# A change to a kernel

A Trainium2 kernel in raw Bass. Each change is traced through the code before it is run; then its result is given, and at the end why.

## The inputs

From the reference program:

~~~python
D_MODEL = 1024
BATCH = 1
SEQ = 256
DEPTH = 1
DEC_BATCH = 1
DEC_SEQ = 512
PAST_LEN = 128
GRID_W = 64
D_MIX = D_MODEL
D_ATTN = D_MIX // 2
D_CONV = D_MIX - D_ATTN
HEAD_DIM = 64
N_HEADS = D_ATTN // HEAD_DIM
NA_ROWS_MAX = 8
NA_COLS = 16
CONV_WIDTH = 31
N_GROUPS = 4
EXPERTS_PER_GROUP = 8
N_EXPERTS = N_GROUPS * EXPERTS_PER_GROUP
TOP_K = 2
D_EXPERT = D_MODEL // 2
MOE_BLOCK = 128
EPS = 1e-6
D_IN = 3 * D_ATTN + 2 * D_CONV
kernel_name = 'hymba_natten_conformer_hmoe_encoder'
_drawn_inputs = setup_inputs
def setup_inputs(seed: int = 0) -> dict:
    key = jax.random.key(seed)
    ks = jax.random.split(key, 24)
    f32 = jnp.float32
    nrm = lambda k, s, sc: jax.random.normal(k, s, f32) * sc
    return {
        'x_prompt': nrm(ks[0], (BATCH, SEQ, D_MODEL), 1.0),
        'x_sample': nrm(ks[1], (DEC_BATCH, DEC_SEQ, D_MODEL), 1.0),
        'norm1_g': 1.0 + nrm(ks[2], (DEPTH, D_MODEL), 0.02),
        'w_in': nrm(ks[3], (DEPTH, D_MODEL, D_IN), D_MODEL ** -0.5),
        'rpb': nrm(ks[4], (DEPTH, N_HEADS, 2 * NA_ROWS_MAX - 1, 2 * NA_COLS - 1), 0.1),
        'attn_out_g': 1.0 + nrm(ks[5], (DEPTH, D_ATTN), 0.02),
        'conv_w': nrm(ks[6], (DEPTH, CONV_WIDTH, D_CONV), CONV_WIDTH ** -0.5),
        'conv_b': nrm(ks[7], (DEPTH, D_CONV), 0.02),
        'conv_ln_g': 1.0 + nrm(ks[8], (DEPTH, D_CONV), 0.02),
        'conv_ln_b': nrm(ks[9], (DEPTH, D_CONV), 0.02),
        'conv_out_g': 1.0 + nrm(ks[10], (DEPTH, D_CONV), 0.02),
        'w_out': nrm(ks[11], (DEPTH, D_MIX, D_MODEL), D_MIX ** -0.5),
        'norm2_g': 1.0 + nrm(ks[12], (DEPTH, D_MODEL), 0.02),
        'w_group': nrm(ks[13], (DEPTH, D_MODEL, N_GROUPS), D_MODEL ** -0.5),
        'b_group': nrm(ks[14], (DEPTH, N_GROUPS), 0.01),
        'w_expert': nrm(ks[15], (DEPTH, N_GROUPS, D_MODEL, EXPERTS_PER_GROUP), D_MODEL ** -0.5),
        'b_expert': nrm(ks[16], (DEPTH, N_GROUPS, EXPERTS_PER_GROUP), 0.01),
        'w_e_gate': nrm(ks[17], (DEPTH, N_EXPERTS, D_MODEL, D_EXPERT), D_MODEL ** -0.5),
        'w_e_up': nrm(ks[18], (DEPTH, N_EXPERTS, D_MODEL, D_EXPERT), D_MODEL ** -0.5),
        'w_e_down': nrm(ks[19], (DEPTH, N_EXPERTS, D_EXPERT, D_MODEL), D_EXPERT ** -0.5),
        'final_g': 1.0 + nrm(ks[20], (D_MODEL,), 0.02),
    }
def setup_inputs(seed=0):
    import zlib
    import numpy as np
    out = dict(_drawn_inputs(seed))
    spreads = {}
    factors = {'conv_ln_g': 2.76,
     'conv_out_g': 2.671,
     'b_group': 15.766,
     'b_expert': 15.764,
     'final_g': 8.711,
     'attn_out_g': 4.898,
     'conv_ln_b': 5.516,
     'norm2_g': 3.916}
    for name, (base, spread) in spreads.items():
        noise = np.random.default_rng([zlib.crc32(name.encode()), seed]).standard_normal(out[name].shape)
        drawn = base * np.exp(spread * noise) if base else spread * noise
        out[name] = __import__('jax').numpy.asarray(drawn.astype(out[name].dtype))
    for name, factor in factors.items():
        out[name] = (out[name] * factor).astype(out[name].dtype)
    return out
~~~

## The kernel

This version passes the check below. Parts that the changes do not touch are left out, as marked.

~~~python
from contextlib import ExitStack
import numpy as np
import concourse.bass as bass
from concourse import mybir
ALU = mybir.AluOpType
ACT = mybir.ActivationFunctionType
F32 = mybir.dt.float32
F32R = mybir.dt.float32r
I32 = mybir.dt.int32
U32 = mybir.dt.uint32
AX = mybir.AxisListType
P = 128
D = 1024
KD = D // P
GRID = 64
LS, LP = 512, 256
T = LS + LP
NT = T // P
NTS = LS // P
SAMPLE, PROMPT = slice(0, LS), slice(LS, T)
RS, RP = LS // GRID, LP // GRID
H, DH = 8, 64
# ... lines 23 to 25 left out
HALO = TAPS // 2
# ... lines 27 to 36 left out
G, EG = 4, 8
# ... lines 38 to 40 left out
BLK = 64
MAXB = 2 * T // BLK + E
NR = G + E
# ... lines 44 to 48 left out
NB = MAXB + 2
# ... lines 50 to 53 left out
VARIANTS = [(RS, 16, 0, 0, 32), (RS, 16, 16, 8, 32), (RS, 16, 48, 32, 32), (RP, 32, 0, 0, 64), (RP, 32, 32, 0, 64)]
NV = len(VARIANTS)
VARIANT_OF = [0, 1, 1, 2, 3, 4]
KEY_COLUMNS_AT = [0, 8, 24, 32]
# ... lines 58 to 60 left out
STRIP_AT = [sum(STRIP_SIZE[:i]) for i in range(NV)]
STRIPS = sum(STRIP_SIZE)
# ... lines 63 to 73 stand in the diff
X_BACK = (0, 1, 3, 4, 2, 5)
W_OUT_FROM, W_OUT_AT = (0, 1, 1, 0), (0, 2, 1, 0)
# ... lines 76 to 78 left out
OUT_BANK = [(0, 1, 5)[s % 3] if s < HALF else (7, 2, 3)[s % 3] for s in range(len(OUT))]
# ... lines 80 to 82 left out
def run_column(run):
    (kind, i), sub = CHUNKS[run // 2], run % 2
    if kind == "conv":
        return 3 * DA + P * i + (0 if sub else D - DA)
    if kind == "qk":
# ... lines 88 to 118 stand in the diff
        work[name] = (COST[name[0]] if cost is None else cost, {d for d in after if d is not None})
    def in_line(name, after, cost=None, line=None):
        key = line or name[0]
        add(name, list(after) + [before.get(key)], cost)
        before[key] = name
    groups = list(GROUP_AT)
    for n, (c, g) in enumerate(groups):
        kind, i = CHUNKS[c]
        for q in range(parts_of(c, g)):
            after = []
# ... lines 129 to 138 stand in the diff
        elif kind == "conv":
            in_line(("out", c, g), [done] + ([("glu", CHUNKS.index(("conv", i - 1)), 2 + g)] if i else []), (0.5, 0.3)[g % 2])
        elif kind == "qk":
# ... lines 142 to 144 left out
    last_group = ("win", len(CHUNKS) - 1, 3, 1)
    for run in range(RUNS):
        if run >= 2:
            in_line(("load", run), [("lo", run - 2)])
# ... lines 149 to 154 stand in the diff
    for h in range(H):
        in_line(("rawl", h), [("raws",)] if h < 4 else [("sh", NT * (h // 2 - 1) - 1)])
        in_line(("bias", h), [("rawl", h)])
    for i in range(JC):
        c = CHUNKS.index(("conv", i))
        for k, (what, _) in enumerate(FIR):
# ... lines 161 to 214 left out
    for s, (n, t) in enumerate(OUT):
        after = [("wlo", n)]
# ... lines 217 to 224 left out
        in_line(("px", s), [("po", s)] + ([("rootc",)] if s == 0 else [("roota",)] if s == HALF else [])
                + ([("xload", X_BACK.index(t) // 4)] if n == 0 else []))
        if n == OUT_CHUNKS - 1:
            in_line(("sq2", t), [("px", s)] + ([("tch", t - 1)] if t == NT - 1 else []))
            in_line(("root2", t), [("sq2", t)])
# ... lines 230 to 243 stand in the diff
def plan():
    work = parts()
    number = {name: n for n, name in enumerate(work)}
    missing = {name: len(after) for name, (_, after) in work.items()}
    followers = {}
    for name, (_, after) in work.items():
        for d in after:
# ... lines 251 to 257 stand in the diff
        ready[engine][name] = at
    for name in work:
        if not missing[name]:
            release(name)
    while len(order) < len(work):
        now, engine = min((max(free[e], min(waiting.values())), e) for e, waiting in ready.items() if waiting)
# ... lines 264 to 276 left out
                release(other)
    return order
# ... lines 279 to 285 stand in the diff
GROUP_AT = accumulation_groups()
ORDER = plan()
ZERO_AFTER = {k: n for n, k in enumerate([k for k in GROUP_AT if k[0] >= ZERO_FROM][:ZERO_TILES])}
# ... lines 289 to 303 left out
def run_freed(run):
    c, sub = divmod(run, 2)
    return GROUP_AT[c, NT - 1 if CHUNKS[c][0] == "v" else 2 * sub + 1] + 1
def encoder(nc, x_prompt, x_sample, norm1, w_in, rpb, vectors, w_out, norm2, router_w, router_b,
            w_gate, w_up, w_down, final_g, y_prompt, y_sample):
    strips = nc.dram_tensor("strips", (H, STRIPS), F32, kind="Internal").ap()
    h_rows = nc.dram_tensor("h_rows", (2 * T, D // 2), F32, kind="Internal").ap()
    results = nc.dram_tensor("results", (4 * T, D // 2), F32, kind="Internal").ap()
    h_whole, results_whole = (a.rearrange("(r s) d -> r (s d)", s=2) for a in (h_rows, results))
    def rows_of(x_p, x_s, t):
        if t < NTS:
            n = P // RS
            return x_s[0].rearrange("(r c) d -> c r d", c=GRID)[n * t:n * t + n]
        n = P // RP
        return x_p[0].rearrange("(r c) d -> c r d", c=GRID)[n * (t - NTS):n * (t - NTS) + n]
    with ExitStack() as ctx:
        def sb(name, shape, dt=F32):
            return ctx.enter_context(nc.sbuf_tensor(name, shape, dt))
        def sem(name):
            return ctx.enter_context(nc.semaphore(name))
# ... lines 324 to 352 left out
        with ExitStack() as middle:
            conv_hi = middle.enter_context(nc.sbuf_tensor("conv_hi", [P, JC, T], F32R))[:]
            middle.enter_context(nc.sbuf_tensor("between", [P, 2 * ZW + FW - JC * T], F32))
            conv_lo = middle.enter_context(nc.sbuf_tensor("conv_lo", [P, JC, T], F32R))[:]
# ... lines 357 to 369 left out
        bias = mid[:, o:].rearrange("p (b v n) -> p b v n", b=4, v=NV)
        n1 = mid[:, o + 2 * NV * 256:o + 2 * NV * 256 + D]
        attn_sq = mid[:, o:o + 3 * T].rearrange("p (b n) -> p b n", b=3)
        h2 = mid[:, 0:NT * D].rearrange("p (t d) -> p t d", t=NT)
        x2T = mid[:, NT * D:NT * D + 2 * D].rearrange("p (b k n) -> p b k n", b=2, k=KD)
# ... lines 375 to 380 left out
        taken_at = [(slot2_gu if t < 4 else slot2_dn)[:, 2 * (t % 4) * D:2 * (t % 4 + 1) * D].rearrange("p (j d) -> p j d", j=2)
                    for t in range(NT)]
        FH = F // 2
# ... lines 384 to 396 left out
        sig = scr[:, 2048:2048 + T]
        n2 = sb("n2", [P, D])
# ... lines 399 to 404 stand in the diff
        n2_column = sb("n2_column", [P, KD])
        ident = sb("ident", [P, P])
        tri = sb("tri", [P, P])
        ones = sb("ones", [P, P])
# ... lines 409 to 414 left out
        ssc = sb("ssc", [P, NT]); rc = sb("rc", [P, NT])
# ... lines 416 to 436 left out
        before = after(SLOTS8 * E)
# ... lines 438 to 449 left out
        lane = sb("lane", [P, P]); tile_at = sb("tile_at", [P, NT]); block_row = sb("block_row", [P, NB]); token = sb("token", [P, 2 * NT])
# ... lines 451 to 465 left out
        gate_of = [sb(f"gate_of{q}", [P, 1]) for q in range(2)]
# ... lines 467 to 475 stand in the diff
        hhi_done = sem("hhi_done")
# ... lines 477 to 479 left out
        win_done = sem("win_done")
        copy_done = sem("copy_done")
        sig_ready, z_done, conv_done = sem("sig_ready"), sem("z_done"), sem("conv_done")
        bias_ready, zero_out, ssc_ready = sem("bias_ready"), sem("zero_out"), sem("ssc_ready")
# ... lines 484 to 490 left out
        mean_done, xc_done, xsq_done, var_done, ssl_ready, rootl, rows_done, zn_done, silu_done = (
            sem("mean_done"), sem("xc_done"), sem("xsq_done"), sem("var_done"), sem("ssl_ready"), sem("rootl"),
            sem("rows_done"), sem("zn_done"), sem("silu_done"))
        asq_added, xsq_added, csq_added = sem("asq_added"), sem("xsq_added"), sem("csq_added")
        csq_done, ssc_done, ssa_done, rootc, roota = (
            sem("csq_done"), sem("ssc_done"), sem("ssa_done"), sem("rootc"), sem("roota"))
        ahi_done, a_done, chi_done, c_done = sem("ahi_done"), sem("a_done"), sem("chi_done"), sem("c_done")
        ohi_done, osplit_done = sem("ohi_done"), sem("osplit_done")
# ... lines 499 to 507 stand in the diff
        up_in = [[sem(f"up_in{s}{q}") for q in range(2)] for s in range(SLOTS)]
# ... lines 509 to 513 left out
        xb_copied = sem("xb_copied")
# ... lines 515 to 521 stand in the diff
        sqf, rootf, fin_done, out_done = sem("sqf"), sem("rootf"), sem("fin_done"), sem("out_done")
        block = ctx.enter_context(nc.Block())
        def columns(g):
            return g // 2, (slice(LS, T) if g % 2 else slice(0, LS)), (LP if g % 2 else LS)
# ... lines 526 to 531 left out
        def in_rows(a, t):
            return a.rearrange("p (r c) -> p r c", r=RS if t < NTS else RP)
        def logits(pe, t):
# ... lines 535 to 544 stand in the diff
                if run >= 2:
                    sp.wait_ge(split_done, run - 1)
# ... lines 547 to 556 stand in the diff
            load_win(3)
            sp.dma_start(wr[:], router_w.rearrange("p (k n) -> p k n", k=KD)).then_inc(small_in, 16)
            sp.dma_start(n2_column[:], bass.AP(norm2.tensor, 0, [[1, P], [P, KD]]), allow_slow_non_contiguous=True).then_inc(small_in, 16)
            sp.dma_start(br[:], bass.AP(router_b.tensor, 0, [[0, P], [1, NR]])).then_inc(small_in, 16)
            sp.dma_start(n2[:], bass.AP(norm2.tensor, 0, [[0, P], [1, D]])).then_inc(norms_in, 16)
            def load_raw(h):
                for v, (R, nq, q0, k0, nk) in enumerate(VARIANTS):
                    src = bass.AP(strips.tensor, h * STRIPS + STRIP_AT[v] + (R - 1) * nk,
                                  [[STRIP_ROWS[v] * nk, nq], [-nk, R], [1, R * nk]])
                    sp.dma_start(bias[:, h % 4, v, :], src).then_inc(raw_in[h % 4], 16)
            def load_w_out(n):
                freed, count = ((split_done, RUNS), (win_done, len(GROUP_AT)), (osplit_done, 2), (osplit_done, 1))[n]
                sp.wait_ge(freed, count)
                part, cols = n // 2, slice(n % 2 * OUT_COLS, (n % 2 + 1) * OUT_COLS)
# ... lines 571 to 577 stand in the diff
                elif what == "raws":
# ... lines 579 to 599 left out
            def load(e, landed, to, w, ks):
# ... lines 601 to 605 left out
            def load_some(e, s, first, end):
                for l in list(in_order(s))[first:end]:
                    load(e, *l)
# ... lines 609 to 625 left out
            for l in early[0]:
                load(0, *l)
# ... lines 628 to 645 stand in the diff
                    load_expert(i, s)
# ... lines 647 to 649 left out
            rest = sp.value_load(table[0:1, 3 * E + 1:3 * E + 2], min_val=2, max_val=3)
            sp.wait_ge(y_out[1], 16 * (pairs + 2))
# ... lines 652 to 658 stand in the diff
            sp.wait_ge(out_done, 16 * NT)
        @block.gpsimd
        def _(pool):
            n_link = [0]
            def link(ins):
                n_link[0] += 1
                ins.then_inc(pch, 1)
                pool.wait_ge(pch, n_link[0])
# ... lines 667 to 673 left out
            nc.gpsimd.memset(ones[:], 1.0).then_inc(consts, 1)
# ... lines 675 to 739 left out
            def load_rows(b, q):
                nc.gpsimd.tensor_copy(idx_of[q][:], row_idx[:, bass.ds(b, 1)]).then_inc(idx_copied, 1)
# ... lines 742 to 744 left out
            def fetch(q):
                pool.indirect_dma_start(
                    out=xb2[q], out_offset=None, in_=h_rows,
                    in_offset=bass.IndirectOffsetOnAxis(ap=idx_of[q][:], axis=0),
                    bounds_check=2 * T - 1, oob_is_err=False).then_inc(xb_in[q], 16)
            def gate_column(b, q):
                nc.gpsimd.tensor_copy(gate_of[q][:], row_gates[:, bass.ds(b, 1)]).then_inc(gate_copied, 1)
            def store_rows(b, q):
                pool.wait_ge(y_evac, b + 2)
                pool.sem_inc(pool_passed, 1)
                nc.gpsimd.tensor_copy(to_of[q][:], idx[:, bass.ds(b, 1)]).then_inc(to_copied, 1)
                pool.wait_ge(to_copied, b + 1)
                pool.sem_inc(pool_passed, 1)
                pool.indirect_dma_start(
# ... lines 759 to 765 stand in the diff
            pool.wait_ge(table_ready, 1)
            pairs = pool.value_load(table[0:1, 3 * E:3 * E + 1], min_val=(E - 7) // 2, max_val=MAXPAIRS)
            rest = pool.value_load(table[0:1, 3 * E + 1:3 * E + 2], min_val=2, max_val=3)
# ... lines 769 to 801 left out
            nc.gpsimd.tensor_copy(late_token[:], row_tokens[:, bass.ds(2 * pairs + rest + 4, 1)]).then_inc(late_copied, 1)
            store_rows(2 * pairs + rest + 3, 0)
            pool.wait_ge(gate_copied, 2 * pairs + rest + 5)
            pool.sem_inc(pool_passed, 1)
            pool.wait_ge(y_out[1], 16 * (pairs + 2))
            pool.wait_ge(y_out[0], 16 * (pairs + rest + 2))
# ... lines 808 to 813 left out
        def _(pe):
            pe.wait_ge(consts, CONSTS)
            def turn_h(t):
# ... lines 817 to 819 left out
                for k in range(KD):
# ... lines 821 to 828 stand in the diff
                if q == 0:
# ... lines 830 to 835 left out
                if n == 0:
                    pe.wait_ge(h_ready, 2 * q + 2)
                    some = slice(2 * P * q, 2 * P * (q + 1))
                    for k in range(KD):
                        for m, (hi_w, hi_h) in enumerate(HI_LO):
                            mm = pe.matmul(ps[:, 0, some], w_split[:, 0, hi_w, k, :], hT[:, k // 4, hi_h, k % 4, some],
                                           start=(k == 0 and m == 0), stop=(k == KD - 1 and m == 2))
                for k in range(q * KD // parts, (q + 1) * KD // parts) if n else ():
                    for m, (hi_w, hi_h) in enumerate(HI_LO):
                        flags = dict(start=(k == 0 and m == 0), stop=(k == KD - 1 and m == 2))
                        if kind == "v":
                            mm = pe.matmul(ps[:, n % 2, 0:2 * P], hT[:, k // 4, hi_h, k % 4, g * P:(g + 1) * P],
                                           split_of(2 * c)[:, :, hi_w, k, :], **flags)
                        else:
                            sub, cols, size = columns(g)
                            mm = pe.matmul(ps[:, n % 2, 0:size], w_split[:, sub, hi_w, k, :], hT[:, k // 4, hi_h, k % 4, cols], **flags)
# ... lines 852 to 938 left out
            def out(g, second):
# ... lines 940 to 957 left out
                for k in range(second * JC // 2, (second + 1) * JC // 2):
                    for m, (hi_w, hi_m) in enumerate(HI_LO):
                        half = mT[:, 1, hi_m] if part else (conv_hi, conv_lo)[hi_m]
                        mm = pe.matmul(ps[:, OUT_BANK[g], :], half[:, k, t * P:(t + 1) * P],
                                       wo_split[W_OUT_AT[n]][:, hi_w, k, :],
                                       start=(k == 0 and m == 0), stop=(k == JC - 1 and m == 2))
                if second:
                    mm.then_inc(wout_done, 1)
            def turn_x2(t):
                pe.wait_ge(x2_done, OUT.index((OUT_CHUNKS - 1, t)) + 1)
# ... lines 968 to 970 left out
                for k in range(KD):
# ... lines 972 to 980 stand in the diff
                elif what == "ht":
                    turn_h(*a)
                elif what == "sc":
# ... lines 984 to 998 left out
                elif what == "rows":
                    pe.wait_ge(rootl, 1)
# ... lines 1001 to 1008 left out
                elif what == "po":
                    out(*a, 1)
                elif what == "tnh":
# ... lines 1012 to 1017 stand in the diff
            n = SLOTS8 * E - 1
            pe.matmul(ps[:, 0, 0:n], ones[:], before[:, 0:n], start=True, stop=False)
# ... lines 1020 to 1022 left out
            pe.matmul(ps[0:E, 1, 0:1], behind, ones[0:E, 0:1], start=True, stop=True).then_inc(order_ps, 1)
# ... lines 1024 to 1028 left out
            pe.matmul(ps[:, 1, E:2 * E], column[:, 2:3].to_broadcast([E, P]), ident[0:E, 0:E], start=True, stop=True).then_inc(order_ps, 1)
            pe.matmul(ps[:, 3, E:2 * E], token[0:E, 0:1].to_broadcast([E, P]), at_place, start=True, stop=True).then_inc(order_ps, 1)
            stay_busy(14)
            for a in range(2 * NT):
                if a % NT == 0:
                    pe.wait_ge(onehot_ready, a // NT + 1)
                for half in range(2):
                    mm = pe.matmul(ps[half * BLK:(half + 1) * BLK, 5, 0:NB], row_hot[:, a, :], block_hot[:, a, :],
# ... lines 1037 to 1040 left out
            for a in range(2 * NT):
                for half in range(2):
                    mm = pe.matmul(ps[half * BLK:(half + 1) * BLK, 2, 0:NB], row_hot[:, a, :], block_hot[:, a, :],
# ... lines 1044 to 1114 left out
            for t in range(NT):
# ... lines 1116 to 1118 left out
                for half in range(2):
                    own = slice(half * BLK, (half + 1) * BLK)
# ... lines 1121 to 1127 stand in the diff
                        mm = pe.matmul(ps[:, 6 * (t % 2) + half, :], ident[:], taken_at[t][:, j, cols],
                                       start=False, stop=(j == stored[-1]))
                mm.then_inc(late_done, 1)
        @block.scalar
# ... lines 1132 to 1163 stand in the diff
                h, v = divmod(n, NV)
                R, nq, q0, k0, nk = VARIANTS[v]
                first_row = RPBROWS // 2 - (R - 1)
# ... lines 1167 to 1171 left out
            def take_out(c, g):
                kind, i = CHUNKS[c]
                n = GROUP_AT[c, g]
                act.wait_ge(win_done, n + 1)
                if kind == "conv":
                    _, cols, size = columns(g)
# ... lines 1178 to 1180 left out
                elif kind == "qk":
                    sub, cols, size = columns(g)
# ... lines 1183 to 1249 left out
            def hi_of_w_out(n):
                act.wait_ge(wout_in[W_OUT_FROM[n]], 16 * (1 + n // 2))
                if n < 2:
                    act.wait_ge(win_done, len(GROUP_AT) - 2 * (1 - n))
# ... lines 1254 to 1258 left out
                nc.scalar.activation(wo_split[W_OUT_AT[n]][:, 0], wo_raw[W_OUT_FROM[n]], ACT.Copy).then_inc(ohi_done, 1)
            def squares_of_x2(t):
                act.wait_ge(x2_done, OUT.index((OUT_CHUNKS - 1, t)) + 1)
                if t >= 1:
                    act.wait_ge(sq2, t)
                nc.scalar.activation(junk, x[:, t, :], ACT.Square, accum_out=ss2[:, t:t + 1]).then_inc(sq2, 1)
# ... lines 1265 to 1275 stand in the diff
                elif what == "hi":
                    hi_of_run(*a)
# ... lines 1278 to 1297 left out
                elif what == "whi":
                    hi_of_w_out(*a)
                elif what == "sq2":
# ... lines 1301 to 1306 stand in the diff
            nc.scalar.activation(ex[:], dd[:], ACT.Exp).then_inc(ex_ready, 1)
            nc.scalar.activation(silu_first[:], half_neg[:, 0:1], ACT.Silu)
            act.wait_ge(gates_ps, 1)
            nc.scalar.activation(row_gates[:], ps[:, 2, 0:NB], ACT.Copy).then_inc(y_evac, 1)
            act.wait_ge(idx_ps, 1)
            nc.scalar.activation(row_tokens[:], ps[:, 5, 0:NB], ACT.Copy).then_inc(tokens_out, 1)
            act.wait_ge(table_ready, 1)
            pairs = act.value_load(table[0:1, 3 * E:3 * E + 1], min_val=(E - 7) // 2, max_val=MAXPAIRS)
            rest = act.value_load(table[0:1, 3 * E + 1:3 * E + 2], min_val=2, max_val=3)
            def expert_block(b, q, stored, evacuated=y_evac):
# ... lines 1317 to 1320 left out
                nc.scalar.activation(hbT[:, 0:KF // 2, :].rearrange("p k n -> p (k n)"), ps[:, 5, 0:KF // 2 * BLK],
                                     ACT.Copy).then_inc(ht_ready[0], 1)
# ... lines 1323 to 1341 left out
            for t in range(NT):
# ... lines 1343 to 1345 left out
                nc.scalar.activation(taken_at[t][:, 1, :], x[:, t, :], ACT.Square, accum_out=ssf[:, t:t + 1]).then_inc(sqf, 1)
        @block.vector
        def _(dve):
            n_link = [0]
            def link(ins):
                n_link[0] += 1
                ins.then_inc(dch, 1)
# ... lines 1353 to 1359 stand in the diff
                    dve.wait_ge(xps, t - 1)
                nc.vector.scalar_tensor_tensor(xs[:, t % 2, :], x[:, t, :], r1[:, t:t + 1], n1,
                                               ALU.mult, ALU.mult).then_inc(xs_ready, 1)
            def lo_of_h(t):
                dve.wait_ge(hhi_done, t + 1)
                src = ps[:, 2 + 2 * (t % 3):4 + 2 * (t % 3), :].rearrange("p a (k n) -> p a k n", n=P)
                cols = slice(t * P, (t + 1) * P)
                nc.vector.tensor_tensor(hT[:, :, 1, :, cols], src, fp32(hT[:, :, 0, :, cols]), ALU.subtract).then_inc(h_ready, 1)
            def lo_of_run(run):
# ... lines 1369 to 1385 stand in the diff
            weights = vec[:, V_CW:V_CW + JC * TAPS].rearrange("p (j k) -> p j k", j=JC)
            link(nc.vector.tensor_tensor(tap_sums, weights[:, :, 0:2 * ODDS:2], weights[:, :, 1:2 * ODDS:2], ALU.add))
            def glu(c, g):
                _, i = CHUNKS[c]
# ... lines 1390 to 1392 left out
                dve.wait_ge(win_done, GROUP_AT[c, g] + 1)
                dve.wait_ge(sig_ready, m + 1)
                first, R, n, cols = ((LS + HALO + 1) // 2, RP, LP, slice(LS, T)) if g % 2 else (0, RS, LS, slice(0, LS))
# ... lines 1396 to 1402 stand in the diff
                if h == 0:
# ... lines 1404 to 1409 left out
            def tap(j, step):
# ... lines 1411 to 1422 left out
                def to_columns(q, g):
                    R, n, at = ((RS, LS, 0), (RP, LP, LS))[g]
                    return conv_out[:, j, at:at + n].rearrange("p (c q r) -> p q r c", q=2, r=R)[:, q]
                def in_sequence(a, g):
                    R, n, at = ((RS, LS // 2, 0), (RP, LP // 2, (LS + HALO + 1) // 2))[g]
# ... lines 1428 to 1494 left out
            def added_squares(first, squares, done, j, ready):
# ... lines 1496 to 1498 left out
                nc.vector.tensor_tensor(first, first, squares, ALU.add).then_inc(ready, 1)
            def normed(j, some, rows):
                dve.wait_ge(xsq_done, j + 1)
                dve.wait_ge(rows_done, rows)
# ... lines 1503 to 1509 left out
            def with_product(g):
                n, t = OUT[g]
                r, cols = (ra if n // 2 else rc), slice(n % 2 * OUT_COLS, (n % 2 + 1) * OUT_COLS)
                if g == 0:
                    dve.wait_ge(rootc, 1)
# ... lines 1515 to 1521 stand in the diff
                nc.vector.scalar_tensor_tensor(x[:, t, cols], ps[:, OUT_BANK[g], :], r[:, t:t + 1], x[:, t, cols],
                                               ALU.mult, ALU.add).then_inc(x2_done, 1)
            def second_norm(t):
# ... lines 1525 to 1530 stand in the diff
                                               x[:, t, :].rearrange("n (p k) -> n p k", k=KD), r2[:, t:t + 1],
                                               n2[:].rearrange("n (p k) -> n p k", k=KD), ALU.mult, ALU.mult).then_inc(h2_ready, 1)
# ... lines 1533 to 1682 left out
            rest = dve.value_load(table[0:1, 3 * E + 1:3 * E + 2], min_val=2, max_val=3)
# ... lines 1684 to 1696 left out
            def expert_block(b, next_q, landed):
                hidden(b)
# ... lines 1699 to 1705 stand in the diff
            dve.wait_ge(gates_ps, 1)
# ... lines 1707 to 1783 left out
~~~

## The check

Each version is built for the chip and then run in the instruction-level simulator with its race detector on. The run must end, and the outputs must be finite and agree with the reference within bounds. A version can fail by a data race, a semaphore race, a deadlock, NaN or inf, wrong values, a read of memory that it has not written, or a refusal by the build. The simulator fills memory that was never written with NaN and refuses most reads of bytes that still belong to an earlier tile. The race detector takes semaphore waits and drains, with what follows from them, as order. Queue order serves between TensorE's matmuls and transposes, except in the row-tile case below; on another engine it does not order a compute instruction's write after an earlier compute instruction's read, whatever the distance. It also counts as data races, when nothing orders them, two engines on one PSUM bank and 32-partition quadrant, reads included; two matmuls from different row tiles of one tiling mode into one bank and quadrant; and two Pool instructions in which different Q7 cores both read or both write the same 16 partitions, the cores being counted from each operand's start partition. A wait on an engine's compute instruction covers its earlier compute instructions. Most reads of SBUF or PSUM bytes last written under another tensor's name are refused, padding included.

## Change 1, to the kernel above

~~~diff
--- before.py
+++ after.py
@@ -63,11 +63,12 @@
 V_CW, V_CB = 0, JC * TAPS
 V_LG, V_LB, V_GO = V_CB + JC, V_CB + 2 * JC, V_CB + 3 * JC
 NVEC = V_GO + KD
-CHUNKS = [('conv', 0), ('conv', 1), ('v', 0), ('v', 1), ('conv', 2), ('conv', 3), ('qk', 0), ('qk', 1), ('qk', 2), ('qk', 3)]
+CHUNKS = [("conv", 0), ("conv", 1), ("v", 0), ("v", 1), ("conv", 2), ("qk", 0), ("conv", 3), ("qk", 1), ("qk", 2), ("qk", 3)]
 RUNS = 2 * len(CHUNKS)
 PAIRS = H // 2
 ASLOTS = PAIRS * NT
-EARLY_RUNS = tuple(2 * CHUNKS.index(("v", 1)) + sub for sub in range(2))
+EARLY_RUNS = tuple(2 * CHUNKS.index(("v", i)) + sub for i in range(2) for sub in range(2))
+ON_SYNC = 4
 ZERO_FROM, ZERO_TILES = 4, 2 * NT
 OUT_COLS = 512
 OUT_CHUNKS = 2 * D // OUT_COLS
@@ -88,31 +89,31 @@
         return P * i + DA * sub
     return 2 * DA + 2 * P * i + P * sub
 HI_LO = [(0, 0), (0, 1), (1, 0)]
+FIRST_GROUPS = (0, 2, 1, 3)
 def groups_of(c):
     return NT if CHUNKS[c][0] == "v" else 4
 def parts_of(c, g):
     return 4 if CHUNKS[c][0] != "v" and g % 2 == 0 and (c, g) != (0, 0) else 2
-COST = dict(part=1.42, narrow=1.47, first=2.93, ht=2.0, sc=0.65, tn=0.45, va=0.6, inv=1.42, mean=0.95, meanb=1.9, var=1.45, rows=1.0, rowsb=0.6, ssc=1.45, asum=1.45,
-            poa=1.42, po=1.43, tnh=0.95, lgt=1.87,
+COST = dict(part=1.42, narrow=1.47, first=2.93, ht=1.05, sc=0.65, tn=0.45, va=0.6, inv=1.42, mean=0.95, meanb=1.9, var=1.45, rows=1.0, rowsb=0.6, ssc=1.45, asum=1.45,
+            poa=1.42, po=1.43, tnh=0.95, lgt=0.95, lgo=0.3, lgc=0.5,
             lo=1.24, bias=1.5, sh=1.05, rinv=0.2, norm=1.05, alo=1.03, wlo=2.3, xc=0.62, xcb=0.36, rstd=0.2,
             zn=0.62, znb=0.36, clo=1.02, sscc=0.2, ssac=0.2, aad=0.98, vad=0.98, cad=0.98, px=0.78, h2=2.07,
             hi=1.07, strip=0.84, ex=2.05, tc=0.62, vo=0.95, ahi=0.92, asq=0.84, sqx=0.84, silu=1.03, chi=0.95, csq=0.84, whi=1.95,
             sq2=1.27, tch=1.02, rootl=1.6, roota=1.6, rootc=1.6, root2=0.9, load=4.7, rawl=5.0, wload=4.5, xload=6.0, raws=0.1)
-ENGINES = dict(PE="win ht sc tn va inv mean meanb var rows rowsb ssc asum poa po tnh lgt",
-               DVE="glu lo tap bias sh rinv norm alo wlo xc xcb rstd zn znb clo aad vad cad sscc ssac px h2",
-               ACT="out hi strip ex tc vo ahi asq sqx silu chi csq whi sq2 tch",
+ENGINES = dict(PE="win ht sc tn va inv mean meanb var rows rowsb ssc asum poa po tnh lgt lgo",
+               DVE="glu lo rest tap bias sh rinv norm alo wlo xc xcb rstd zn znb clo aad vad cad sscc ssac px h2",
+               ACT="out hi strip ex tc vo ahi asq sqx silu chi csq whi sq2 tch lgc",
                POOL="rootl roota rootc root2", DMA="load rawl wload xload raws")
 ENGINE = {what: engine for engine, names in ENGINES.items() for what in names.split()}
-FIRST = dict(win=22, ht=26, sc=8, tn=5, va=14, inv=6, mean=16, meanb=16, var=19, rows=2, rowsb=18, ssc=0, asum=19, poa=23, po=23, tnh=-5, lgt=26,
-             glu=15, lo=1, tap=22, bias=7, sh=14, rinv=13, norm=1, alo=10, wlo=22, xc=4, xcb=3, rstd=21, zn=4, znb=18, clo=5, aad=0, vad=4, cad=17, sscc=13, ssac=7, px=19, h2=-2,
-             out=-2, hi=1, strip=40, ex=21, tc=19, vo=6, ahi=28, asq=22, sqx=-1, silu=2, chi=23, csq=3, whi=11, sq2=14, tch=16,
-             rootl=1, roota=16, rootc=17, root2=4,
-             load=0, rawl=1, wload=13, xload=3, raws=0)
+FIRST = dict(win=50, ht=1, sc=10, tn=8, va=8, inv=7, mean=15, meanb=3, var=2, rows=0, rowsb=0, ssc=3, asum=6, poa=45, po=45, tnh=20, lgt=2, lgo=0,
+             glu=0, lo=1, rest=-9, tap=60, bias=20, sh=5, rinv=4, norm=4, alo=12, wlo=2, xc=4, xcb=4, rstd=0, zn=4, znb=4, clo=1, sscc=0, ssac=2, aad=9, vad=4, cad=3, px=0, h2=2,
+             out=0, hi=1, strip=40, ex=5, tc=3, vo=2, ahi=12, asq=14, sqx=4, silu=0, chi=0, csq=4, whi=3, sq2=1, tch=0, lgc=0,
+             rootl=0, roota=0, rootc=0, root2=0, load=0, rawl=1, wload=2, xload=3, raws=0)
 BEHIND = {("tnh", t): 46 for t in (3, 4)}
 TURN_BANK = (4, 0, 4, 0, 4, 2)
 TABLE = dict(ex="exp", silu="silu")
-FIRST_LO = (0.0, 8.5)
-HANDOVER, LANDING, PATIENCE, SWITCH = 0.13, 2.0, dict(PE=0.1, DVE=0.1, ACT=0.1), 1.3
+FIRST_LO, REST_LO = (0.0, 4.9), 3.7
+HANDOVER, LANDING, PATIENCE, SWITCH = 0.13, 2.0, dict(DVE=0.25), 1.3
 def parts():
     work, before = {}, {}
     def add(name, after, cost=None):
@@ -129,10 +130,10 @@
             if q == 0:
                 after += [("lo", 2 * c), ("lo", 2 * c + 1)] if kind == "v" else [("lo", 2 * c + g // 2)]
                 after += [taker(*groups[n - 2])] if n >= 2 else []
+                after += [("rest",)] if (c, g) == (0, 1) else []
             in_line(("win", c, g, q), after, COST["first" if n == 0 else "narrow" if kind == "v" or g % 2 else "part"], "win")
-            if n == 0 and q == 0:
-                for t in range(NTS, NT):
-                    in_line(("ht", t), [], line="win")
+            if n == 0:
+                in_line(("ht", NTS + q), [], line="win")
         done = ("win", c, g, parts_of(c, g) - 1)
         if kind == "conv" and g >= 2:
             in_line(("glu", c, g), [done, ("out", c, g - 2)] + ([("tap", i - 2, LAST_STEP)] if i >= 2 else []), (0.95, 0.55)[g % 2])
@@ -149,6 +150,8 @@
             old = run_before(run)
             in_line(("hi", run), [("load", run)] + ([last_part(old)] if old is not None else []))
         in_line(("lo", run), [("hi", run)] if run >= 2 else [], None if run >= 2 else FIRST_LO[run])
+        if run == 1:
+            add(("rest",), [("lo", 1)], REST_LO)
     for n in range(H * NV):
         in_line(("strip", n), [])
     add(("raws",), [("strip", H * NV - 1)])
@@ -230,14 +233,15 @@
             in_line(("h2", t), [("root2", t)])
             in_line(("tnh", t), [("px", s)] + ([("tch", t - 2)] if t >= 2 and TURN_BANK[t] == TURN_BANK[t - 2] else []))
             in_line(("tch", t), [("tnh", t)] + ([("lgt", t - 2)] if t >= 2 else []))
-            in_line(("lgt", t), [("tch", t)])
+            in_line(("lgt", t), [("tch", t)] + ([("lgc", t - 1)] if t else [("h2", 0)]))
+            in_line(("lgc", t), [("lgt", t)] + ([("lgo", t - 2)] if t >= 2 else []))
+            in_line(("lgo", t), [("lgc", t)])
     return work
 def taker(c, g):
     return ("glu" if CHUNKS[c][0] == "conv" and g >= 2 else "out", c, g)
 def run_before(run):
-    if run in EARLY_RUNS or run < 2:
-        return None
-    return run - 4 if run - 2 in EARLY_RUNS else run - 2
+    same = [r for r in range(run % 2, run, 2) if (r in EARLY_RUNS) == (run in EARLY_RUNS)]
+    return same[-1] if same else None
 def last_part(run):
     c, sub = divmod(run, 2)
     return ("win", c, NT - 1, 1) if CHUNKS[c][0] == "v" else ("win", c, 2 * sub + 1, 1)
@@ -251,7 +255,7 @@
             followers.setdefault(d, []).append(name)
     ready, free, over, order, table = {e: {} for e in ENGINES}, dict.fromkeys(ENGINES, 0.0), {}, [], None
     def release(name):
-        engine, at = ENGINE[name[0]], 8.0 if name[0] == "strip" else 0.0
+        engine, at = ENGINE[name[0]], 8.8 if name[0] == "strip" else 0.0
         for d in work[name][1]:
             other = ENGINE[d[0]]
             at = max(at, over[d] + (LANDING if other == "DMA" else 0.0) + (HANDOVER if other != engine else 0.0))
@@ -279,7 +283,7 @@
 def accumulation_groups():
     at, n = {}, 0
     for c in range(len(CHUNKS)):
-        for g in range(groups_of(c)):
+        for g in range(groups_of(c)) if c else FIRST_GROUPS:
             at[c, g] = n
             n += 1
     return at
@@ -399,6 +403,8 @@
         fin_g = n2[:]
         spare = sb("spare", [P, D])
         xb = spare[:, 0:HD]
+        parts_T = spare[:, 0:2 * P].rearrange("p (b n) -> p b n", b=2)
+        both_halves = spare[:, 2 * P:2 * P + NR]
         vec = sb("vec", [P, NVEC])
         wr = sb("wr", [P, KD, NR])
         br = sb("br", [P, NR])
@@ -467,9 +473,9 @@
         even = sb("even", [1, MAXPAIRS]); cnt2 = sb("cnt2", [1, 2])
         table = sb("table", [1, 4 * E + 2], I32)
         ps = ctx.enter_context(nc.psum_tensor("ps", [P, 8, 512], F32))
-        x_in = [sem(f"x_in{t}") for t in range(NT)]
+        tile_in = [sem(f"tile_in{t}") for t in range(NT)]
         vec_in, small_in, norms_in = sem("vec_in"), sem("small_in"), sem("norms_in")
-        n1_in = sem("n1_in")
+        n1_in, n1_spread = sem("n1_in"), sem("n1_spread")
         win_in = [sem(f"win_in{b}") for b in range(2)]
         wout_in = [sem(f"wout_in{b}") for b in range(2)]
         hi_done, split_done = sem("hi_done"), sem("split_done")
@@ -499,9 +505,11 @@
         wout_done, x2_done = sem("wout_done"), sem("x2_done")
         sq2, root2, h2_ready, x2t_done, x2t_ready, lg_done = (
             sem("sq2"), sem("root2"), sem("h2_ready"), sem("x2t_done"), sem("x2t_ready"), sem("lg_done"))
+        part_done, part_copied = sem("part_done"), sem("part_copied")
         gd_ready, ge_ready, order_ready, order_ps, dd_ready, ex_ready, dest_ready, table_ready = (
             sem("gd_ready"), sem("ge_ready"), sem("order_ready"), sem("order_ps"), sem("dd_ready"), sem("ex_ready"),
             sem("dest_ready"), sem("table_ready"))
+        last_h2_out = sem("last_h2_out")
         h2_out, onehot_ready, idx_ps, idx_ready, idx_copied = (
             sem("h2_out"), sem("onehot_ready"), sem("idx_ps"), sem("idx_ready"), sem("idx_copied"))
         gate_in = [[sem(f"gate_in{s}{q}") for q in range(2)] for s in range(SLOTS)]
@@ -515,7 +523,6 @@
         gu_done, sg_ready, hb_ready, ht_ps, ht_ready = (
             [sem(f"{what}{h}") for h in range(2)] for what in ("gu_done", "sg_ready", "hb_ready", "ht_ps", "ht_ready"))
         pe_passed, pool_passed, gu_half = sem("pe_passed"), sem("pool_passed"), sem("gu_half")
-        taken_in = [sem(f"taken_in{t}") for t in range(NT)]
         stored_added, xf_done = sem("stored_added"), sem("xf_done")
         tokens_out, late_copied, late_ready, late_y, late_done = (
             sem("tokens_out"), sem("late_copied"), sem("late_ready"), sem("late_y"), sem("late_done"))
@@ -535,10 +542,15 @@
             pe.wait_ge(x2t_ready, t + 1)
             if t == 0:
                 pe.wait_ge(h2_ready, 1)
+            if t:
+                pe.wait_ge(part_copied, 2 * t)
             for k in range(KD):
-                mm = pe.matmul(ps[:, 6, t * NR:(t + 1) * NR], x2T[:, t % 2, k, :], wr[:, k, :],
-                               start=(k == 0), stop=(k == KD - 1))
-            mm.then_inc(lg_done, 1)
+                half = slice(64 * (k % 2), 64 * (k % 2) + NR)
+                mm = pe.matmul(ps[half, 6, 256:256 + P], wr[:, k, :], x2T[:, t % 2, k, :], start=(k < 2), stop=(k >= KD - 2))
+            mm.then_inc(part_done, 1)
+        def logits_by_token(pe, t):
+            pe.wait_ge(part_copied, 2 * t + 2)
+            pe.matmul(ps[:, 6, t * NR:(t + 1) * NR], parts_T[:, t % 2, :], both_halves, start=True, stop=True).then_inc(lg_done, 1)
         @block.sync
         def _(sp):
             def load_win(run):
@@ -547,10 +559,10 @@
                 col = run_column(run)
                 sp.dma_start(w_raw[:, run % 2], w_in[0, :, col:col + P].rearrange("(k p) n -> p k n", p=P)
                              ).then_inc(win_in[run % 2], 16)
-            sp.dma_start(x[:, 0, :], rows_of(x_prompt, x_sample, 0)).then_inc(x_in[0], 16)
-            sp.dma_start(n1, bass.AP(norm1.tensor, 0, [[0, P], [1, D]])).then_inc(n1_in, 16)
-            sp.dma_start(x[:, 3, :], rows_of(x_prompt, x_sample, 3)).then_inc(x_in[3], 16)
-            load_win(0)
+            for t in range(NT):
+                sp.dma_start(x[:, t, :], rows_of(x_prompt, x_sample, t)).then_inc(tile_in[t], 16)
+                if t == NTS - 1:
+                    load_win(0)
             load_win(1)
             sp.dma_start(vec[:], vectors).then_inc(vec_in, 16)
             load_win(2)
@@ -571,7 +583,7 @@
                 sp.dma_start(wo_raw[W_OUT_FROM[n]], w_out[0, (1 - part) * DA:(2 - part) * DA, cols].rearrange(
                     "(k p) n -> p k n", p=P)).then_inc(wout_in[W_OUT_FROM[n]], 16)
             def load_x(t):
-                sp.dma_start(x[:, t, :], rows_of(x_prompt, x_sample, t)).then_inc(x_in[t], 16)
+                sp.dma_start(x[:, t, :], rows_of(x_prompt, x_sample, t)).then_inc(tile_in[t], 16)
             for what, *a in ORDER:
                 if what == "load" and a[0] >= 4:
                     load_win(*a)
@@ -628,18 +640,17 @@
             sp.wait_ge(osplit_done, OUT_CHUNKS)
             for l in early[1]:
                 load(1, *l)
-            for t in range(NT):
+            for t in range(ON_SYNC):
                 sp.wait_ge(h2_ready, t + 1)
                 sp.dma_start(h_whole[t * P:(t + 1) * P, :], h2[:, t, :]).then_inc(h2_out, 16)
+            sp.wait_ge(h2_out, 16 * ON_SYNC)
+            load_some(2, 2, 4, 6)
             sp.wait_ge(wout_done, NT * OUT_CHUNKS)
             for e in range(2):
                 for l in pieces[e]:
                     if l not in early[e]:
                         load(e, *l)
             sp.dma_start(fin_g, bass.AP(final_g.tensor, 0, [[0, P], [1, D]])).then_inc(norms_in, 16)
-            sp.wait_ge(h2_out, 16 * NT)
-            sp.wait_ge(x2t_done, NT)
-            load_some(2, 2, 4, 6)
             sp.wait_ge(table_ready, 1)
             with sp.Fori(1, E // SLOTS) as i:
                 for s in range(SLOTS):
@@ -652,7 +663,7 @@
             sp.wait_ge(y_out[0], 16 * (pairs + rest + 2))
             for t in range(NT):
                 for j in range(2):
-                    sp.dma_start(taken_at[t][:, j, :], results_whole[j * T + t * P:j * T + (t + 1) * P, :]).then_inc(taken_in[t], 16)
+                    sp.dma_start(taken_at[t][:, j, :], results_whole[j * T + t * P:j * T + (t + 1) * P, :]).then_inc(tile_in[t], 16)
             for t in range(NT):
                 sp.wait_ge(fin_done, t + 1)
                 sp.dma_start(rows_of(y_prompt, y_sample, t), x[:, t, :]).then_inc(out_done, 16)
@@ -759,7 +770,8 @@
                     out=results, out_offset=bass.IndirectOffsetOnAxis(ap=to_of[q][:], axis=0), in_=yb2[q], in_offset=None,
                     bounds_check=4 * T - 1, oob_is_err=False).then_inc(y_out[q], 16)
             pool.wait_ge(zero_out, 16 * ZERO_TILES)
-            pool.wait_ge(h2_out, 16 * NT)
+            pool.wait_ge(h2_out, 16 * ON_SYNC)
+            pool.wait_ge(last_h2_out, 16 * (NT - ON_SYNC))
             for q in range(2):
                 pool.wait_ge(idx_ready, q + 1)
                 fetch(q)
@@ -821,8 +833,18 @@
                     mm = pe.transpose(ps[:, 2 + 2 * (t % 3) + k // 4, (k % 4) * P:(k % 4 + 1) * P],
                                       xs[:, t % 2, k * P:(k + 1) * P], ident[:])
                 mm.then_inc(xps, 1)
+            def stay_busy(products):
+                for _ in range(products):
+                    pe.matmul(ps[:, 7, 0:P], ident[:], lane[:], start=True, stop=True)
+            pe.wait_ge(n1_in, 16)
+            for half in range(2):
+                mm = pe.matmul(ps[:, half, :], ones[0:1, :], n1[0:1, half * 512:(half + 1) * 512], start=True, stop=True)
+            mm.then_inc(n1_spread, 1)
+            stay_busy(18)
             for t in range(NTS):
                 turn_h(t)
+                if t < 2:
+                    stay_busy(4)
             def win(c, g, q):
                 kind, i = CHUNKS[c]
                 n, parts = GROUP_AT[c, g], parts_of(c, g)
@@ -972,9 +994,6 @@
                     mm = pe.transpose(ps[:, bank + k // 4, (k % 4) * P:(k % 4 + 1) * P],
                                       x[:, t, k * P:(k + 1) * P], ident[:])
                 mm.then_inc(x2t_done, 1)
-            def stay_busy(products):
-                for _ in range(products):
-                    pe.matmul(ps[:, 7, 0:P], ident[:], lane[:], start=True, stop=True)
             for what, *a in ORDER:
                 if what == "win":
                     win(*a)
@@ -1012,6 +1031,8 @@
                     turn_x2(*a)
                 elif what == "lgt":
                     logits(pe, *a)
+                elif what == "lgo":
+                    logits_by_token(pe, *a)
             pe.wait_ge(x2_done, len(OUT))
             stay_busy(26)
             pe.wait_ge(order_ready, 1)
@@ -1121,7 +1142,7 @@
                     mm = pe.matmul(ps[:, 6 * (t % 2) + half, :], late_hot[own, t, :], yb2[1][own, :],
                                    start=True, stop=(not stored))
                 if stored:
-                    pe.wait_ge(taken_in[t], 32)
+                    pe.wait_ge(tile_in[t], 64)
                 for j in stored:
                     for half in range(2):
                         cols = slice(half * 512, (half + 1) * 512)
@@ -1132,32 +1153,33 @@
         def _(act):
             def hi_of_run(run):
                 act.wait_ge(win_in[run % 2], 16 * (run // 2 + 1))
-                if run in EARLY_RUNS:
+                if run_before(run) is not None:
+                    act.wait_ge(win_done, run_freed(run_before(run)))
+                elif run in EARLY_RUNS:
                     act.wait_ge(win_done, 1)
-                elif run >= 2:
-                    act.wait_ge(win_done, run_freed(run_before(run)))
                 nc.scalar.activation(split_of(run)[:, run % 2, 0], w_raw[:, run % 2], ACT.Copy).then_inc(hi_done, 1)
             def hi_of_h(t):
                 act.wait_ge(xps, t + 1)
                 src = ps[:, 2 + 2 * (t % 3):4 + 2 * (t % 3), :].rearrange("p a (k n) -> p a k n", n=P)
                 nc.scalar.activation(hT[:, :, 0, :, t * P:(t + 1) * P], src, ACT.Copy).then_inc(hhi_done, 1)
             def squares_of_x(t):
-                act.wait_ge(x_in[t], 16)
+                act.wait_ge(tile_in[t], 16)
                 if t >= 1:
                     act.wait_ge(sq1, t)
                 nc.scalar.activation(junk, x[:, t, :], ACT.Square, accum_out=ss1[:, t:t + 1]).then_inc(sq1, 1)
-            for t in (1, 2, 4, 5):
-                act.dma_start(x[:, t, :], rows_of(x_prompt, x_sample, t)).then_inc(x_in[t], 16)
-            for t in range(NTS):
-                squares_of_x(t)
+            act.dma_start(n1[0:1, :], bass.AP(norm1.tensor, 0, [[D, 1], [1, D]])).then_inc(n1_in, 16)
+            squares_of_x(0)
+            squares_of_x(1)
             hi_of_h(0)
+            squares_of_x(2)
             hi_of_h(1)
+            squares_of_x(3)
             hi_of_run(0)
             hi_of_h(2)
             squares_of_x(4)
             hi_of_h(3)
+            hi_of_run(1)
             squares_of_x(5)
-            hi_of_run(1)
             hi_of_h(4)
             hi_of_h(5)
             def write_strip(n):
@@ -1265,11 +1287,17 @@
             def turned_x2(t):
                 act.wait_ge(x2t_done, t + 1)
                 if t >= 2:
-                    act.wait_ge(lg_done, t - 1)
+                    act.wait_ge(part_done, t - 1)
                 bank = TURN_BANK[t]
                 nc.scalar.activation(x2T[:, t % 2, :, :].rearrange("p k n -> p (k n)"),
                                      ps[:, bank:bank + 2, :].rearrange("p a b -> p (a b)"),
                                      ACT.Copy).then_inc(x2t_ready, 1)
+            def parts_out(t):
+                act.wait_ge(part_done, t + 1)
+                if t >= 2:
+                    act.wait_ge(lg_done, t - 1)
+                for half in (slice(0, NR), slice(64, 64 + NR)):
+                    nc.scalar.activation(parts_T[half, t % 2, :], ps[half, 6, 256:256 + P], ACT.Copy).then_inc(part_copied, 1)
             for what, *a in ORDER:
                 if what == "out":
                     take_out(*a)
@@ -1301,6 +1329,11 @@
                     squares_of_x2(*a)
                 elif what == "tch":
                     turned_x2(*a)
+                elif what == "lgc":
+                    parts_out(*a)
+            for t in range(ON_SYNC, NT):
+                act.wait_ge(h2_ready, t + 1)
+                act.dma_start(h_whole[t * P:(t + 1) * P, :], h2[:, t, :]).then_inc(last_h2_out, 16)
             act.wait_ge(gd_ready, 1)
             nc.scalar.activation(ge[:], gd[:], ACT.Exp).then_inc(ge_ready, 1)
             act.wait_ge(dd_ready, 1)
@@ -1353,7 +1386,8 @@
                 dve.wait_ge(dch, n_link[0])
             nc.vector.memset(zpad, 0.0)
             link(nc.vector.memset(spare[:], 0.0))
-            dve.wait_ge(n1_in, 16)
+            dve.wait_ge(n1_spread, 1)
+            link(nc.vector.tensor_copy(n1, ps[:, 0:2, :].rearrange("p a b -> p (a b)")))
             def scaled(t):
                 dve.wait_ge(root1, t + 1)
                 if t >= 2:
@@ -1369,17 +1403,18 @@
                 dve.wait_ge(hi_done, run + 1)
                 hi, lo = split_of(run)[:, run % 2, 0], split_of(run)[:, run % 2, 1]
                 nc.vector.tensor_tensor(lo, w_raw[:, run % 2], fp32(hi), ALU.subtract).then_inc(split_done, 1)
-            for t in range(3):
-                scaled(t)
+            scaled(0)
+            scaled(1)
             lo_of_h(0)
+            scaled(2)
+            lo_of_h(1)
             scaled(3)
-            lo_of_h(1)
             lo_of_run(0)
             lo_of_h(2)
             scaled(4)
             lo_of_h(3)
+            lo_of_run(1)
             scaled(5)
-            lo_of_run(1)
             lo_of_h(4)
             lo_of_h(5)
             dve.wait_ge(vec_in, 16)
@@ -1396,7 +1431,7 @@
                 first += HALO // 2
                 phases = zpad[:, i % 2, :].rearrange("p (q n) -> p q n", q=2)[:, :, first:first + n // 2]
                 nc.vector.tensor_tensor(phases.rearrange("p q (r c) -> p c q r", r=R),
-                                        ps[:, g % 2, 0:n].rearrange("p (c q r) -> p c q r", q=2, r=R),
+                                        ps[:, GROUP_AT[c, g] % 2, 0:n].rearrange("p (c q r) -> p c q r", q=2, r=R),
                                         sig[:, cols].rearrange("p (c q r) -> p c q r", q=2, r=R), ALU.mult).then_inc(z_done, 1)
             def bias_of(h):
                 b = h % 4
@@ -1515,7 +1550,7 @@
                 if g == HALF:
                     dve.wait_ge(roota, 1)
                 if n == 0:
-                    dve.wait_ge(x_in[t], 32)
+                    dve.wait_ge(tile_in[t], 32)
                 dve.wait_ge(wout_done, g + 1)
                 if n >= 2:
                     dve.wait_ge(x2_done, OUT.index((n - 2, t)) + 1)
@@ -1525,6 +1560,9 @@
                 if t == 0:
                     dve.wait_ge(norms_in, 16)
                     dve.wait_ge(small_in, 48)
+                    dve.wait_ge(zero_out, 16 * ZERO_TILES)
+                    link(nc.vector.memset(parts_T, 0.0))
+                    link(nc.vector.tensor_tensor(both_halves, ident[:, 0:NR], ident[:, 64:64 + NR], ALU.add))
                     link(nc.vector.tensor_tensor(wr[:], wr[:], n2_column[:].unsqueeze(2).to_broadcast([P, KD, NR]), ALU.mult))
                 dve.wait_ge(root2, t + 1)
                 nc.vector.scalar_tensor_tensor(h2[:, t, :].rearrange("n (k p) -> n p k", k=KD),
@@ -1699,7 +1737,7 @@
                 rows_in(b + 1)
                 copy_rows(b + 2, next_q, landed)
             def with_stored(t, j):
-                dve.wait_ge(taken_in[t], 32)
+                dve.wait_ge(tile_in[t], 64)
                 if j:
                     dve.wait_ge(stored_added, BY_VECTOR.index((t, 0)) + 1)
                 nc.vector.tensor_tensor(x[:, t, :], x[:, t, :], taken_at[t][:, j, :], ALU.add).then_inc(stored_added, 1)
~~~

### Trace

1. Hunks in order.
- Header: `CHUNKS` swaps `conv 3` and `qk 0`, `EARLY_RUNS` becomes runs 4..7, and `ON_SYNC = 4`.
- Plan: `FIRST_GROUPS`, weights, new items `rest`, `lgc`, `lgo`, `ht` split over q, `run_before`, first-chunk order.
- Storage: `parts_T` and `both_halves` inside `spare`.
- Semaphores: `tile_in` (merging `x_in` and `taken_in`), `n1_spread`, `part_done`, `part_copied`, `last_h2_out`.
- Router: two column halves in bank 6, columns 256..383, then a combining product.
- Sync: all x loads, h2 stores 0..3, `load_some(2, 2, 4, 6)` moved up.
- Pool: waits for both h2 counts.
- PE: norm1 spread through banks 0 and 1, `stay_busy` moved early (bank 7).
- ACT: one-row norm1 DMA, new prelude order, `parts_out`, h2 stores 4 and 5.
- DVE: n1 copy, prelude order, glu bank, `tile_in` counts, spare reset.

2. norm1. ACT loads row 0 of `n1`, count 16. PE waits `n1_in`, then multiplies `ones[0:1, :]` (K=1, M=128) by 512 columns into bank 0 and 512 into bank 1. `n1_spread` sits on the second product, and matmuls complete in order. DVE waits for it, copies two banks to all of `n1`, and `link` holds `scaled(0)`. The overwrite of row 0 is after PE's read. Bank 0 is next written by win (0,0), which waits `h_ready` 2, reached by DVE after the linked copy. Closed.

3. Early `stay_busy`. It writes bank 7. `turn_h(2)` uses banks 6 and 7, but the fillers stop after t=1 and precede it on the PE. ACT reads bank 7 only after `xps` 3, so no bank conflict. It also reads `lane`, which formerly was first read after `x2_done`. PE begins with `pe.wait_ge(consts, CONSTS)`; whether `CONSTS` counts the write of `lane` is in left-out lines. This stays a residual doubt.

4. Prelude deadlock? ACT: squares 0, 1, h0, sq2, h1, sq3, run 0, h2, sq4, h3, run 1, sq5, h4, h5. DVE: scaled 0, 1, lo0, scaled 2, lo1, scaled 3, run 0, lo2, scaled 4, lo3, run 1, scaled 5, lo4, lo5. `hi_of_h(0)` needs `xps` 1, hence scaled 0 and sq 0: available. Scaled 2 needs sq 2 and `xps` 1: available after h0. Scaled 4 needs sq 4, after h2, which needs only turn 2. PE then does win (0,0,0) (`h_ready` 2), turn 4, win part 1 (`h_ready` 4, from lo3 after scaled 4), turn 5 (scaled 5 after run 1). Each wait is fed by something earlier, so there is no cycle.

5. `ht 5` now follows win (0,0,1), so `win_done` 1 no longer covers turn 5. Does `hi_of_run(4)`, which waits only `win_done` 1, overwrite something turn 5 reads? ACT reaches it after `hi_of_h(5)`, which waited `xps` 6. That covers turn 5 and, through it, scaled 5 and the squares.

6. First chunk order: n is 0,1,2,3 for g 0,2,1,3. Run 0 is last read by (0,1), n=2, so `run_freed(0)` is 3; run 1 gives 4. glu (0,2) now reads bank `GROUP_AT % 2` = 1 and (0,3) also 1, matching the `n % 2` target. Out (0,1) must read bank 0; its lines are left out, though `n` is defined beside them. The left-out PE waits at `q == 0` are likewise not guessed at.

7. Weight buffers. `run_before`: 2→0, 4→None, 6→4, 8→2, 9→3. Run 6 waits `run_freed(4)`: chunk 2's last v group has n=13, so 14. Run 8 waits run 2: (1,1) is n=5, so 6. hi and load are in sequence, and load run waits `split_done` run−1, so raw buffers hold.

8. `tile_in`: 16 on first load, 32 on reload (`X_BACK` names all six tiles), 64 after two result loads. The results load follows the `y_out` waits, long after the 32 wait. No wait can be met by a different mixture.

9. Router products. k even goes to partitions 0..11, k odd to 64..75; `start` at k=0 and k=1, stop at 6 and 7. Zero regions are quadrants 0 and 2 separately, as the Trainium skill states for a first matmul's clearing. Row tile is the same throughout. `both_halves` row p and row 64+p both select column p, so the combining product sums halves; other rows of `parts_T` are zero by memset. That memset follows `zero_out` of all 12 stores that read `spare`, and precedes `h2_ready` 1, which lgt 0 awaits. Values agree.

10. Bank 6: ACT `parts_out(t)` reads quadrants 0 and 2 after `part_done` t+1. Can PE's lgo t−1 write the bank then? It waits only `part_copied` 2t. If the order were lgt t then lgo t−1, nothing would separate them, and the skill's PSUM page makes any such pairing a collision. Beside the item before it in its own line, lgo t−1 depends on lgc t−1 alone, and lgt t on lgc t−1 and tch t; so, with lgo t−2 placed before lgt t−1, lgt t is never ready sooner. When both are ready, `lgo=0` meets `lgt=2`. The table reads as smaller goes first: `BEHIND` gives tnh 46 against po 45, and `rest=-9` must follow lo 1 at once. Then lgo t−1 precedes lgt t and `part_done` covers it. The selecting lines are left out, so this rests on that reading. lgt t+1 waits `part_copied` 2t+2.

11. Reuse: `x2T` slot for t≥2 waits `part_done` t−1, meaning lgt t−2. `parts_T` slot waits `lg_done` t−1, meaning lgo t−2. Both right.

12. h2: SP stores 0..3 (64), ACT stores 4 and 5 (32), Pool awaits both. The moved load needs its target inside h2 tiles 0..3. The down slot holds two `2 * D` blocks, so 4·D floats, equal to those four tiles; its address is left out. The dropped `x2t_done` wait concerns reads of x, and the h2 tiles were already overwritten before their stores.

13. Weighing: no printed line fails. The riskiest access is lgo's write to bank 6 beside ACT's read, closed by `lgo=0` against `lgt=2` with lgt's dependence on `("lgc", t - 1)`. Lesser doubts are `lane` and the moved load. The forecast is a pass, with a data race as the likeliest alternative.

Verdict before the run: it passes the check (chance of passing: 71 in 100).

### Result

The version failed with a data race.

~~~text
RaceCondition: Single-core race (core 0)
WRITE(n2) without proper synchronization with prior op READ(n2) which is DVE instruction #444, but this WRITE is only synchronized with DVE instructions through #441. The current op is SDMA packets on HWDGE queue of SP (qSPDynamicHW) engines 0,1,2,3,4,5,6,7,8,9,10,11,12,13,14,15 (#103 on engine 0).
Prior Instruction I-5773 : DVE TensorScalarPtr wait:S[root2]>=5 out=[dt.float32@big_set+4096:[[17552, 128], [1, 128], [128, 8]]] in=[dt.float32@x_set+4096:[[6144, 128], [1, 1024]], dt.float32@r2_set+4:[[6, 128], [1, 1]], dt.float32@n2_set:[[1024, 128], [1, 1024]]] op0=AluOpType.mult reverse0=False op1=AluOpType.mult reverse1=False apply_transpose=False is_tensor_scalar_addr=False is_scalar_tensor_tensor=True is_tensor_tensor_scan=False negate_second_output=False  update:S[h2_ready]++1
Current Instruction I-196 :  SP DMACopy out=[dt.float32@n2_set:[[1024, 128], [1, 1024]]] in=[dt.float32@in_final_g_set:[[0, 128], [1, 1024]]] queue=qSPDynamicHW mode=Copy oob_is_err=True cce_op=AluOpType.bypass single_packet=False ant_dge_precooked=True  update:S[norms_in]+=16
~~~

## Trying a fix

The WRITE is SP's load of `final_g` into `n2`, since `fin_g = n2[:]`. The READ, DVE #444, waits `root2` for 5, so it is `second_norm(4)`, which multiplies by `n2[:]`. Before the change SP stored all six tiles, waiting `h2_ready` up to `NT`, ahead of that load. `range(ON_SYNC)` stops those waits at 4; `wout_done` does not order the norms of tiles 4 and 5. Moving the last two stores to ACT thus removed the order. The dropped `h2_out` total also leaves SP without a wait on those stores' reads of `h2`. A repair must put norms 4 and 5 before the load. ACT issues each store after its `h2_ready` count, so waiting `last_h2_out` just before `fin_g` supplies both orders and leaves the weight loads early.

~~~diff
--- before.py
+++ after.py
@@ -651,4 +651,5 @@
                     if l not in early[e]:
                         load(e, *l)
+            sp.wait_ge(last_h2_out, 16 * (NT - ON_SYNC))
             sp.dma_start(fin_g, bass.AP(final_g.tensor, 0, [[0, P], [1, D]])).then_inc(norms_in, 16)
             sp.wait_ge(table_ready, 1)
~~~

`last_h2_out` reaches 32 only when both ACT stores have landed, and ACT issued them after `h2_ready` 5 and 6, so every read of `n2` by `second_norm` precedes the overwrite. ACT's stores need nothing that SP loads after this wait, so no cycle is visible. No space or count changes. The remaining risk is a fault hidden behind this one, such as the moved load without `x2t_done`, whose target is left out, or the router's bank 6. Chance of passing: 80 in 100.

The patched version passed the check.

The pass confirms that waiting for tiles 4 and 5 closes the race; the patched version was not run on a chip. It cures the fault but adds more order than needed: `h2_ready` 6 would do, while `last_h2_out` also holds `final_g` and what follows on SP until both stores land. ACT could issue that load after its own loop. The cause's "without a wait" is too strong: SP's later `y_out` waits follow Pool's wait on `last_h2_out`.

## Why change 1 failed

`fin_g` and `n2` are the same bytes, so `final_g` may be loaded only after all six reads by `second_norm`. Before the change SP's own waits on `h2_ready`, one before each of its six h2 stores, gave that order.

By the SBUF page of the Trainium skill, DMA and engines use separate ports, so port contention does not hold the DMA back; here SP's semaphore waits are what order its load after DVE's reads. On a chip the row could land before a late norm, and h2 of tiles 4 or 5 would be scaled by `final_g`.

The trace in hindsight. Step 12 went wrong. It took the shortened loop as a matter of h2 storage and of the moved `load_some`, asked only about the dropped `x2t_done` wait, and never listed what else the removed `h2_ready` 5 and 6 ordered. The `fin_g` load stands in the same hunk, and `fin_g = n2[:]` stands as context in the diff; with the read in `second_norm` they show a write whose printed waits reach only four of six reads.

Step 13's claim that no printed line fails falls with step 12. Step 12 set aside the dropped `x2t_done` wait as concerning reads of x and left the address of the moved load open; the runs show neither to be false. Step 9 miscounted, and step 10 took over its quadrants: `NR = G + E`, with G of 4 and the reference's 32 experts, is 36 and not 12. The two halves lie on partitions 0..35 and 64..99 and take quadrants 0 and 1, and 2 and 3; the two zero regions are still apart, so the conclusion there stands. Step 10's reading of the `FIRST` weights was not proved; no run contradicts it. The doubts over `lane` and the moved load were not reported, and the patched version leaves both as they are.

To carry over. When a loop of waits on one queue is shortened or moved to another engine, list every later access on the old queue, resolve its aliases, and recount which earlier reads and writes of the same bytes the remaining waits still cover.
